# A change to a kernel

A Trainium2 kernel in raw Bass. Each change is traced through the code before it is run; then its result is given, and at the end why.

## The inputs

From the reference program:

~~~python
D_MODEL = 1024
BATCH = 1
SEQ = 512
DEPTH = 1
DEC_BATCH = 8
DEC_SEQ = 1
PAST_LEN = 1024
PAGE_SIZE = 128
N_GROUPS = 3
GROUP_WINDOWS = (128, 512, 2048)
GROUP_DILATIONS = (1, 4, 16)
HEADS_PER_GROUP = 8
HEAD_DIM = 64
ATTN_WIDTH = HEADS_PER_GROUP * HEAD_DIM
QKV_WIDTH = N_GROUPS * ATTN_WIDTH
CONV_CH = D_MODEL
CONV_WIDTH = 31
D_FF = 4 * D_MODEL
BLOCK = 128
IN_WIDTH = 3 * QKV_WIDTH + 2 * CONV_CH + 2 * D_MODEL
EPS = 1e-6
ATTN_SCALE = 1.0 / math.sqrt(HEAD_DIM)
kernel_name = "dilated_swa_conformer_conv_gated_hybrid_step"
_drawn_inputs = setup_inputs
def setup_inputs(seed: int = 0) -> dict:
    key = jax.random.key(seed)
    ks = jax.random.split(key, 24)
    f32 = jnp.float32
    nrm = lambda k, shape, scale: jax.random.normal(k, shape, f32) * scale
    inp = {}
    inp['x_prompt'] = nrm(ks[0], (BATCH, SEQ, D_MODEL), 1.0)
    inp['x_sample'] = nrm(ks[1], (DEC_BATCH, DEC_SEQ, D_MODEL), 1.0)
    for g in range(N_GROUPS):
        lb = min(GROUP_WINDOWS[g], PAST_LEN)
        shape = (DEPTH, DEC_BATCH, lb, HEADS_PER_GROUP, HEAD_DIM)
        inp['cache_k%d' % (g + 1)] = nrm(ks[2 + 2 * g], shape, 1.0)
        inp['cache_v%d' % (g + 1)] = nrm(ks[3 + 2 * g], shape, 1.0)
    inp['state_conv'] = nrm(ks[8], (DEPTH, DEC_BATCH, CONV_WIDTH - 1, CONV_CH), 0.5)
    inp['norm1_g'] = 1.0 + nrm(ks[9], (DEPTH, D_MODEL), 0.05)
    inp['w_in'] = nrm(ks[10], (DEPTH, D_MODEL, IN_WIDTH), D_MODEL ** -0.5)
    inp['q_norm_g'] = 1.0 + nrm(ks[11], (DEPTH, N_GROUPS, HEAD_DIM), 0.05)
    inp['k_norm_g'] = 1.0 + nrm(ks[12], (DEPTH, N_GROUPS, HEAD_DIM), 0.05)
    inp['conv_w'] = nrm(ks[13], (DEPTH, CONV_WIDTH, CONV_CH), CONV_WIDTH ** -0.5)
    inp['conv_b'] = nrm(ks[14], (DEPTH, CONV_CH), 0.01)
    inp['conv_ln_g'] = 1.0 + nrm(ks[15], (DEPTH, CONV_CH), 0.05)
    inp['conv_ln_b'] = nrm(ks[16], (DEPTH, CONV_CH), 0.01)
    inp['w_attn_out'] = nrm(ks[17], (DEPTH, ATTN_WIDTH, D_MODEL), ATTN_WIDTH ** -0.5)
    inp['w_conv_out'] = nrm(ks[18], (DEPTH, CONV_CH, D_MODEL), CONV_CH ** -0.5)
    inp['w_o'] = nrm(ks[19], (DEPTH, D_MODEL, D_MODEL), D_MODEL ** -0.5)
    inp['norm2_g'] = 1.0 + nrm(ks[20], (DEPTH, D_MODEL), 0.05)
    inp['w_ff1'] = nrm(ks[21], (DEPTH, D_MODEL, D_FF), D_MODEL ** -0.5)
    inp['w_ff2'] = nrm(ks[22], (DEPTH, D_FF, D_MODEL), D_FF ** -0.5)
    return inp
def setup_inputs(seed=0):
    import zlib
    import numpy as np
    out = dict(_drawn_inputs(seed))
    spreads = {}
    factors = {'q_norm_g': 8.0, 'conv_b': 8.0, 'conv_ln_g': 2.84, 'conv_ln_b': 8.0}
    for name, (base, spread) in spreads.items():
        noise = np.random.default_rng([zlib.crc32(name.encode()), seed]).standard_normal(out[name].shape)
        drawn = base * np.exp(spread * noise) if base else spread * noise
        out[name] = __import__('jax').numpy.asarray(drawn.astype(out[name].dtype))
    for name, factor in factors.items():
        out[name] = (out[name] * factor).astype(out[name].dtype)
    return out
~~~

## The kernel

This version passes the check below. Parts that the changes do not touch are left out, as marked.

~~~python
from contextlib import ExitStack
import concourse.bass as bass
from concourse import mybir
F32 = mybir.dt.float32
F32R = mybir.dt.float32r
I32 = mybir.dt.int32
ALU = mybir.AluOpType
ACT = mybir.ActivationFunctionType
AX = mybir.AxisListType
P = 128
D = 1024
KT = D // P
TP = 512
NB = TP // P
TS = 8
T = TP + TS
HT = T // 2
G = 3
# ... lines 19 to 21 left out
CW = 31
DFF = 4096
EPS = 1e-6
NEG = -1e30
LOWEST = -3e38
DIL = (1, 4, 16)
# ... lines 28 to 32 left out
COL_GB = COL_GA + D
COL_GATE_A = COL_GB + D
COL_GATE_C = COL_GATE_A + D
U_GLU = 0
U_QKV = U_GLU + 16
PER_T = 9 + 2
U_CGATE = U_QKV + 4 * PER_T
U_COUT = U_CGATE + 8
U_AOUT = U_COUT + 8
U_WO = U_AOUT + 4
U_FF = U_WO + 8
# ... lines 44 to 49 stand in the diff
    cuts, at = [], 0
    for slot in range(17):
        n = 2 if slot == 0 else 3
        cuts.append(taps[at:at + n])
        at += n
    assert at >= len(taps)
    return cuts
def build_step(nc, x_prompt, x_sample, cache_k1, cache_v1, cache_k2, cache_v2, cache_k3, cache_v3,
               state_conv, norm1_g, w_in, q_norm_g, k_norm_g, conv_w, conv_b, conv_ln_g, conv_ln_b,
               w_attn_out, w_conv_out, w_o, norm2_g, w_ff1, w_ff2,
               y_prompt, y_sample, pk1, pv1, pk2, pv2, pk3, pv3, p_conv,
# ... lines 61 to 67 left out
    with ctx:
        def sem(name):
            return ctx.enter_context(nc.semaphore(name))
        BASE = 16512
        def place(name, shape, dt, at):
            size = 4
            for n in shape[1:]:
                size *= n
            at = (at + 31) // 32 * 32
            return nc.alloc_sbuf_tensor_at(name, shape, dt, offset=BASE + at), at + size
        pos = 0
        x_high, pos = place("x_high", [P, KT, T], F32R, pos)
        x_low, pos = place("x_low", [P, KT, T], F32R, pos)
        w_raw0, pos = place("w_raw0", [P, KT, P], F32, pos)
        w_raw1, pos = place("w_raw1", [P, KT, P], F32, pos)
        w_high0, pos = place("w_high0", [P, KT, P], F32R, pos)
        w_high1, pos = place("w_high1", [P, KT, P], F32R, pos)
        w_low0, pos = place("w_low0", [P, KT, P], F32R, pos)
        w_low1, pos = place("w_low1", [P, KT, P], F32R, pos)
        w_raw, w_high, w_low = (w_raw0, w_raw1), (w_high0, w_high1), (w_low0, w_low1)
        ident, pos = place("ident", [P, P], F32, pos)
        ones, pos = place("ones", [P, P], F32, pos)
        head_ones, pos = place("head_ones", [P, P], F32, pos)
        mask, pos = place("mask", [P, G, TP], F32, pos)
        dist, pos = place("dist", [P, P], I32, pos)
        dist_mod, pos = place("dist_mod", [P, P], I32, pos)
        mod_mask, pos = place("mod_mask", [P, P], F32, pos)
        qk_gain, pos = place("qk_gain", [P, 6], F32, pos)
        NCV = CW + 4
        chan, pos = place("chan", [P, KT, NCV], F32, pos)
        C_BIAS, C_LNG, C_LNB, C_N2 = CW, CW + 1, CW + 2, CW + 3
        eps_col, pos = place("eps_col", [P, 1], F32, pos)
        credit, pos = place("credit", [P, 8], F32, pos)
        s_small, pos = place("s_small", [P, 16], F32, pos)
# ... lines 102 to 107 stand in the diff
        UW = CW - 1 + T
        U0 = pos
        u_in, pos = place("u_in", [P, KT, UW], F32, pos)
        conv, pos = place("conv", [P, KT, T], F32, pos)
        attn, pos = place("attn", [P, 4, T], F32, pos)
        QR = pos
        at = QR
        x_tok, at = place("x_tok", [P, 5, D], F32, at)
        gain1, at = place("gain1", [P, D], F32, at)
        junk, at = place("junk", [P, D], F32, at)
        xn_tok, at = place("xn_tok", [P, 2, D], F32, at)
        chan_rows, at = place("chan_rows", [NCV, D], F32, at)
        state_rows, at = place("state_rows", [120, 2, D], F32, at)
# ... lines 121 to 125 left out
        k_tok, at = place("k_tok", [P, NB, G, P], F32, at)
# ... lines 127 to 132 left out
        gate_stage = glu_sig
        GEND = at
        state, at = place("state", [P, KT, TS, CW - 1], F32, at)
        assert at <= 212863 - 64, at
        c_high, _ = place("c_high", [P, KT, T], F32R, U0)
        at = QR
        c_low, at = place("c_low", [P, KT, T], F32R, at)
        KB = at
        kbuf, at = place("kbuf", [P, TS, AW], F32, at)
        qbuf, at = place("qbuf", [P, TS, AW], F32, at)
        _, at2 = place("x_tok2_", [P, 5, D], F32, KB)
# ... lines 144 to 165 left out
        o_high = nc.alloc_sbuf_tensor_at("o_high", [P, 4, T], F32R, offset=BASE + U0 + 4 * KT * UW)
        o_low = nc.alloc_sbuf_tensor_at("o_low", [P, 4, T], F32R, offset=BASE + U0 + 4 * KT * UW + 16 * T)
# ... lines 168 to 176 left out
        assert at <= GA - 4 * KT * T, (at, GA)
        y_feat, at = place("y_feat", [P, 2, T], F32, GA + 4 * T * 8)
        y_tok, at = place("y_tok", [P, 2, NB, P], F32, at)
        ys_tok, at = place("ys_tok", [TS, 2, P], F32, at)
        assert at <= 212863 - 64, at
        ps = ctx.enter_context(nc.psum_tensor("ps", [P, 8, 512], F32))
        def pair(n):
            return ps[:, 2 * n:2 * n + 2, 0:HT]
        def halves(a):
            return a.rearrange("p (h c) -> p h c", h=2)
        gate_rows = nc.dram_tensor("gate_rows", [P, KT, T], F32).ap()
        scratch = nc.dram_tensor("new_qkv", [3, TS, G, AW], F32).ap()
        raw_full = [sem("raw_full0"), sem("raw_full1")]
        cast_done = sem("cast_done")
# ... lines 191 to 197 stand in the diff
        qkg_in = sem("qkg_in")
        consts = sem("consts")
        pool_c = sem("pool_c")
        dve_c = sem("dve_c")
        mask_done = sem("mask_done")
        x_sq = sem("x_sq")
        x_var = sem("x_var")
        x_sd = sem("x_sd")
        x_rs = sem("x_rs")
# ... lines 207 to 213 left out
        state_done = sem("state_done")
# ... lines 215 to 217 left out
        sconv = sem("sconv")
        sq_done = sem("sq_done")
        tb_full = sem("tb_full")
        tb_free = sem("tb_free")
# ... lines 222 to 234 left out
        rows_free = sem("rows_free")
# ... lines 236 to 249 left out
        gate_copied = sem("gate_copied")
# ... lines 251 to 275 left out
        s_out = sem("s_out")
# ... lines 277 to 287 left out
        hid_done = sem("hid_done")
        hid_hi = sem("hid_hi")
        hid_lo = sem("hid_lo")
# ... lines 291 to 296 stand in the diff
        new_rows = sem("new_rows")
        win = w_in[0].rearrange("(k p) n -> p k n", p=P)
        wao = w_attn_out[0].rearrange("(k p) n -> p k n", p=P)
        wco = w_conv_out[0].rearrange("(k p) n -> p k n", p=P)
        wo = w_o[0].rearrange("(k p) n -> p k n", p=P)
        wf1 = w_ff1[0].rearrange("(k p) n -> p k n", p=P)
        wf2 = w_ff2[0].rearrange("(q k p) n -> q p k n", q=4, p=P)
# ... lines 304 to 311 stand in the diff
                sp.dma_start(w_raw[a % 2][:, :, :] if dst is None else dst, src).then_inc(raw_full[a % 2], 16)
            def copy_rows(g, which, b):
                src = rows((cache_k, cache_v)[which][g])
# ... lines 315 to 317 left out
                sp.dma_start(dst[bass.ds(b, 1), 0:n, :], src[bass.ds(b, 1), skip:skip + n, :]).then_inc(copies, 16)
            for u in range(2):
                load(u, 0, 0, win[:, :, COL_GA + u * D:COL_GA + u * D + P])
            sp.dma_start(chan_rows[0:CW, :], conv_w[0]).then_inc(chan_in, 16)
            for r, vec in ((C_BIAS, conv_b), (C_LNG, conv_ln_g), (C_LNB, conv_ln_b), (C_N2, norm2_g)):
                sp.dma_start(chan_rows[r:r + 1, :], vec).then_inc(chan_in, 16)
            sp.dma_start(state_rows[:, :, :], state_conv[0].rearrange("(h b) r c -> (b r) h c", h=2)).then_inc(state_in, 16)
# ... lines 325 to 345 left out
            with sp.Fori(0, 2) as it:
                for j in range(4):
                    load(U_COUT + j, 4, it, wco[:, :, bass.ds(it * 4 * P + j * P, P)])
            with sp.Fori(0, 2) as it:
                for j in range(2):
                    load(U_AOUT + j, 2, it, wao[:, :, bass.ds(it * 4 * P + j * 2 * P, 2 * P)],
                         w_raw[j][:, :, :].rearrange("p k n -> p (k n)").rearrange("p (k n) -> p k n", k=4))
            with sp.Fori(0, 2) as it:
                for j in range(4):
                    load(U_WO + j, 4, it, wo[:, :, bass.ds(it * 4 * P + j * P, P)])
            for c in range(2):
                with sp.Fori(0, 4) as it:
                    for j in range(4):
                        load(U_FF + 32 * c + j, 4, it, wf1[:, :, bass.ds(it * 4 * P + 16 * c * P + j * P, P)])
                    copy_rows(2, 0, it + 4 * c)
                with sp.Fori(0, 4) as it:
# ... lines 362 to 367 stand in the diff
            sp.wait_ge(kv_stored, 16 * 6 * 4)
# ... lines 369 to 375 stand in the diff
            tb = [0]
            def bank():
                n = tb[0]
                tb[0] += 1
                pe.wait_ge(tb_free, cnt(TB_PER_T, n + 1))
                return 6 + n % 2
            def project(i):
                if i < 2:
                    pe.wait_ge(o_norm, cnt(8, 2))
                elif i == 2:
                    pe.wait_ge(gate_copied, cnt(2, 2))
# ... lines 387 to 399 stand in the diff
                    mm = pe.matmul(ps[:, bank(), 0:HT], head_ones[:, :], square[:, i % 2, h * HT:(h + 1) * HT], start=True, stop=True)
                mm.then_inc(tb_full, 2)
            def kv_transposes(src):
                nb = bank()
                for blk in range(NB):
                    mm = pe.transpose(ps[:, nb, blk * P:(blk + 1) * P], src[:, blk * P:(blk + 1) * P], ident[:, :])
                mm.then_inc(tb_full, 1)
            def new_transposes(srcs):
                nb = bank()
                for g in range(G):
                    mm = pe.transpose(ps[0:TS, nb, g * P:(g + 1) * P], srcs[:, g, TP:T], ident[:, :])
                mm.then_inc(tb_full, 1)
            def score(j):
                hh, b = j // 4, j % 4
                hp = slice(hh * E, (hh + 1) * E)
                if j:
                    pe.wait_ge(exp_done, cnt(8, j))
# ... lines 417 to 425 left out
            def attend(j):
# ... lines 427 to 429 left out
                pe.wait_ge(exp_done, cnt(8, j + 1))
# ... lines 431 to 434 left out
                        mm = pe.transpose(ps[:, nb, n * P:(n + 1) * P], probs[:, j % 2, c0:c0 + P], ident[:, :])
                    mm.then_inc(tb_full, 1)
# ... lines 437 to 443 stand in the diff
                    if gi + 2 < len(groups):
                        turn(gi + 2)
                    for n, (g, kb) in enumerate(groups[gi]):
                        c0 = (4 * gi + n) * P
# ... lines 448 to 457 stand in the diff
                project(i)
                if 1 <= i <= 6:
                    sums(i - 1)
            for i in (3, 4):
                if i == 3:
                    pe.wait_ge(norm_done, cnt(6, 5))
                kv_transposes(qk[:, i, :])
            project(8)
            pe.wait_ge(norm_done, cnt(6, 6))
            kv_transposes(qk[:, 5, :])
            pe.wait_ge(v_done, cnt(3, 2))
# ... lines 469 to 471 left out
            new_transposes(qk[:, 0:G, :])
            pe.wait_ge(v_done, cnt(3, 3))
# ... lines 474 to 479 stand in the diff
                    score(j + 1)
                attend(j)
            pe.wait_ge(o_norm, cnt(8, 8 + 2))
            nb = bank()
# ... lines 484 to 490 stand in the diff
                if not part:
                    pe.wait_ge(split_done, at_(a + 1 + 2, b, it))
                wh, wl = w_high[a % 2], w_low[a % 2]
                nk = KT
                if cols is not None:
                    nk = 4
                    wh = wh[:, :, :].rearrange("p k n -> p (k n)").rearrange("p (k n) -> p k n", k=4)
                    wl = wl[:, :, :].rearrange("p k n -> p (k n)").rearrange("p (k n) -> p k n", k=4)
                for k in (range(nk) if part is None else (part,)):
                    if ready is not None:
                        ready(k)
                    n0 = 0 if cols is None else cols
                    for n, (w, x) in enumerate(((wh, high), (wh, low), (wl, high))):
                        for h in range(2):
                            mm = pe.matmul(out[:, h, :], w[:, k, n0:n0 + P], x[:, k0 + k, h * HT:(h + 1) * HT],
                                           start=(first and k == 0 and n == 0), stop=(last and k == nk - 1 and n == 2))
                return mm
# ... lines 508 to 541 left out
            def tile(n, b, it):
                pe.wait_ge(tile_free, at_(n + 1, b, it))
                return pair(n % 2)
# ... lines 545 to 564 left out
            for j in range(8):
                unit(U_COUT + j, 0, 0, tile(8 + j, 0, 0), c_high, c_low,
                     ready=(lambda k: pe.wait_ge(c_low_done, k + 1)) if j == 0 else None).then_inc(unit_done, 1)
# ... lines 568 to 585 left out
            pe.wait_ge(ln_rs, 1)
            for ct in range(4):
                for b in range(TS):
# ... lines 589 to 602 stand in the diff
                for b in range(NB):
                    mm = pe.transpose(ps[:, 4 + k % 3, b * P:(b + 1) * P], x_tok2[:, b, k * P:(k + 1) * P], ident[:, :])
                mm.then_inc(xt_full, 1)
            for k in range(KT):
                mm = pe.transpose(ps[:, 7, k * TS:(k + 1) * TS], x_tok2[0:TS, NB, k * P:(k + 1) * P], ident[0:TS, 0:TS])
            mm.then_inc(xt_full, 1)
            with pe.Fori(0, 2) as it:
                for j in range(4):
                    unit(U_WO + j, 4, it, tile(24 + j, 4, it), c_high, c_low,
                         ready=(lambda k: pe.wait_ge(m_low, k + 1)) if j == 0 else None).then_inc(unit_done, 1)
            for c in range(2):
                base = U_FF + 32 * c
                tiles = 32 + 24 * c
                if c == 0:
                    for j in range(4):
                        unit(base + j, 0, 0, tile(tiles + j, 0, 0), x_high, x_low,
                             ready=(lambda k: pe.wait_ge(hn_low, k + 1)) if j == 0 else None).then_inc(unit_done, 1)
# ... lines 620 to 662 left out
        def ln_silu(act, k):
            act.wait_ge(ln_scaled, k + 1)
            act.activation(conv[:, k, :], conv[:, k, :], ACT.Silu, scale=chan[:, k, C_LNG:C_LNG + 1],
                           bias=chan[:, k, C_LNB:C_LNB + 1]).then_inc(silu_done, 1)
            act.wait_ge(silu_done, k + 1)
            act.activation(c_high[:, k, :], conv[:, k, :], ACT.Copy).then_inc(c_high_done, 1)
        def act_pair(act, cast, done, tt, t2):
            def cnt(per_t, n):
                return at_(per_t * t2 + n, 2 * per_t, tt)
            def next_cast(i):
                cast(U_QKV + PER_T * t2 + i + 2, 2 * PER_T, tt)
            tb = [0]
            def copy_bank(dst, np_, ncols, view=None):
                n = tb[0]
                tb[0] += 1
                act.wait_ge(tb_full, cnt(TB_PER_T, n + 1))
                src = ps[0:np_, 6 + n % 2, 0:ncols]
                if view:
                    src = src.rearrange("p (b c) -> p b c", c=P)
                return act.activation(dst, src, ACT.Copy)
            def root(i):
                tb[0] += 2
                act.wait_ge(tb_full, cnt(TB_PER_T, tb[0]))
                act.activation(halves(rstd[:, i % 2, :]), ps[:, 6:8, 0:HT], ACT.Ln, scale=1.0 / E, bias=eps_col[:, :]).then_inc(tb_free, 2)
# ... lines 687 to 692 stand in the diff
                    act.activation(halves(square[:, i % 2, :]), pair(i % 3), ACT.Square).then_inc(sq_done, 1)
                else:
                    act.activation(halves(v_feat[:, i - 6, :]), pair(i % 3), ACT.Copy).then_inc(v_done, 1)
                if 1 <= i <= 6:
# ... lines 697 to 705 stand in the diff
            copy_bank(new_tok[:, 0, :, :], TS, G * P, True).then_inc(tb_free, 1)
            copy_bank(v_tok[:, :, 2, :], P, 512, True).then_inc(tb_free, 1)
            copy_bank(new_tok[:, 1, :, :], TS, G * P, True).then_inc(tb_free, 1)
            copy_bank(new_tok[:, 2, :, :], TS, G * P, True).then_inc(tb_free, 1)
            def exponent(j):
                b = j % 4
                act.wait_ge(max_done, cnt(8, j + 1))
# ... lines 713 to 720 left out
            for j in range(8):
                b = j % 4
                n = (min(b, 1) + 1) + 2 * (b + 1)
                for c0 in range(0, n, 4):
                    m = min(4, n - c0)
# ... lines 726 to 734 stand in the diff
        def _(act):
            def cast(a, b, it):
                act.wait_ge(raw_full[a % 2], at_(16 * (a // 2 + 1), 8 * b, it))
                act.wait_ge(unit_done, at_(a + 1, b, it))
# ... lines 739 to 754 stand in the diff
            act.activation(chan[:, :, :], ps[:, 3, 0:KT * NCV], ACT.Copy).then_inc(chan_done, 1)
            for i in range(5):
                n = P if i < NB else TS
                act.wait_ge(x_tr, i + 1)
                act.activation(x_high[:, :, i * P:i * P + n],
                               ps[:, 2 * (i % 2):2 * (i % 2) + 2, :].rearrange("p h (k c) -> p (h k) c", k=4)[:, :, 0:n],
                               ACT.Copy).then_inc(x_high_done, 1)
            act.wait_ge(state_tr, 1)
            act.activation(state[:, :, :, :].rearrange("p (h k) b r -> p h (k b r)", h=4), ps[:, 4:8, 0:480], ACT.Copy).then_inc(state_done, 1)
            with act.Fori(0, 4) as it:
                for j in range(4):
                    cast(U_GLU + j + 2, 4, it)
                    if j % 2:
                        done(U_GLU + j, 4, it)
                        act.wait_ge(u_done, at_(j // 2 + 1, 2, it))
                        act.activation(halves(glu_sig[:, j // 2, :]), pair(j), ACT.Sigmoid).then_inc(glu_sig_done, 1)
# ... lines 771 to 867 left out
        def x_part(dve, i):
            n = P if i < NB else TS
            dve.wait_ge(x_high_done, i + 1)
            dve.tensor_tensor(x_low[:, :, i * P:i * P + n],
                              ps[:, 2 * (i % 2):2 * (i % 2) + 2, :].rearrange("p h (k c) -> p (h k) c", k=4)[:, :, 0:n],
                              x_high[:, :, i * P:i * P + n].bitcast(F32), ALU.subtract).then_inc(x_low_done, 1)
# ... lines 874 to 896 left out
        def dve_pair(dve, split, tt, t2):
            def cnt(per_t, n):
                return at_(per_t * t2 + n, 2 * per_t, tt)
# ... lines 900 to 902 left out
            def taps(slot):
                for tile, k in cuts[slot]:
                    n = tt * 4 + 2 * t2 + tile
                    before = at_(8 * GLU_TAPS + per_t * t2 + made[0] - 1, 2 * per_t, tt)
                    tap(dve, n, k, before)
                    made[0] += 1
            def norm(i):
                dve.wait_ge(rs_done, cnt(6, i + 1))
                dve.scalar_tensor_tensor(halves(qk[:, i, :]), pair(i % 3), qk_gain[:, i:i + 1], halves(rstd[:, i % 2, :]),
                                         ALU.mult, ALU.mult).then_inc(norm_done, 1)
            for i in range(9):
# ... lines 914 to 920 stand in the diff
                dve.memset(job_sum[:, j % 2, 0:3], 0.0)
                for g in range(G):
                    n = (min(b, 1) + 1 if g == 0 else b + 1) * P
                    dve.tensor_tensor_reduce(ps[:, g, 512 - n:512], ps[:, g, 512 - n:512], mask[:, g, 512 - n:512], 1.0,
                                             LOWEST, ALU.add, ALU.max, job_max[:, j % 2, g:g + 1]).then_inc(masked, 1)
                dve.wait_ge(masked, cnt(24, 3 * j + 3))
                dve.tensor_reduce(job_max[:, j % 2, 3:4], job_max[:, j % 2, 0:3], AX.X, ALU.max, negate=True).then_inc(max_done, 1)
            def finish(j):
                dve.wait_ge(exp_done, cnt(8, j + 1))
                dve.tensor_reduce(job_sum[:, j % 2, 3:4], job_sum[:, j % 2, 0:3], AX.X, ALU.add).then_inc(sum_done, 1)
                dve.wait_ge(sum_done, cnt(8, j + 1))
                dve.reciprocal(job_sum[:, j % 2, 3:4], job_sum[:, j % 2, 3:4]).then_inc(rsum_done, 1)
                dve.wait_ge(rsum_done, cnt(8, j + 1))
                dve.wait_ge(o_done, cnt(8, j + 1))
# ... lines 935 to 947 stand in the diff
                dve.wait_ge(cast_done, at_(a + 1, b, it))
                dve.tensor_tensor(w_low[a % 2][:, :, :], w_raw[a % 2][:, :, :], w_high[a % 2][:, :, :].bitcast(F32),
                                  ALU.subtract).then_inc(split_done, 1)
            def done(a, b, it):
                dve.wait_ge(unit_done, at_(a + 1 + 2, b, it))
            for i, (s, n) in enumerate(((split_done, 2), (unit_done, 2), (tile_free, 2), (tb_free, 2),
                                        (o_norm, 2), (u_done, 2), (y_copied, 2), (rows_free, 1))):
                dve.memset(credit[:, i:i + 1], 0.0).then_inc(s, n)
            dve.memset(s_small[:, 3:4], 0.0).then_inc(gate_copied, 2)
# ... lines 957 to 985 stand in the diff
            with dve.Fori(0, 4) as it:
                for j in range(4):
                    split(U_GLU + j + 2, 4, it)
                    n = it * 2 + j // 2
                    if j % 2:
                        dve.wait_ge(glu_sig_done, at_(j // 2 + 1, 2, it))
                        dve.tensor_tensor(halves(u_in[:, bass.ds(n, 1), CW - 1:UW].rearrange("p o c -> p (o c)")), pair(j - 1),
                                          halves(glu_sig[:, j // 2, :]), ALU.mult).then_inc(u_done, 1)
                        dve.wait_ge(u_done, at_(j // 2 + 1 + 2, 2, it))
                        glu_taps(n, j // 2, 0, it)
                        if j == 3:
# ... lines 997 to 1025 stand in the diff
            for j in range(8):
                split(U_CGATE + j + 2, 0, 0)
                if j in (0, 1):
                    dve.wait_ge(mean_done, 1)
                    for k in range(4 * j, 4 * (j + 1)):
                        dve.tensor_tensor(halves(conv[:, k, :]), halves(conv[:, k, :]), ps[:, 4:6, 0:HT], ALU.subtract).then_inc(centred, 1)
                if j in (1, 2):
                    for k in range(4 * (j - 1), 4 * j):
# ... lines 1034 to 1036 left out
                        else:
                            dve.wait_ge(csq_sum, k)
                            dve.tensor_tensor(ln_sum[:, :], ln_sum[:, :], ln_sq[:, k % 4, :], ALU.add).then_inc(csq_sum, 1)
                if j == 3:
                    dve.wait_ge(ln_rs, 1)
                if j in (3, 4):
                    for k in range(4 * (j - 3), 4 * (j - 2)):
                        dve.tensor_tensor(conv[:, k, :], conv[:, k, :], ln_rstd[:, :], ALU.mult).then_inc(ln_scaled, 1)
# ... lines 1045 to 1049 left out
            for j in range(8):
                if j == 0:
                    dve.wait_ge(tile_free, 8 + 2)
                split(U_COUT + j + 2, 0, 0)
                done(U_COUT + j, 0, 0)
                gc = halves(gate_c[:, j, :])
                dve.tensor_tensor(gc, pair(j % 2), gc, ALU.mult).then_inc(tile_free, 1)
                if j == 2:
                    dve.wait_ge(s_ptc, 2)
                    dve.wait_ge(v_in[1], 16)
                    for h in range(2):
                        qh = by_head(qbuf, P, 4 * h, 4 * h + 4)
                        dve.tensor_tensor(qh, qh, prob_of(1, P, 4 * h, 4 * h + 4), ALU.mult).then_inc(v_sum, 1)
                if j in (4, 5):
                    h = j - 4
                    dve.wait_ge(v_weighted, 1)
# ... lines 1066 to 1072 stand in the diff
                    dve.tensor_tensor(qh, qh, by_head(kbuf2, SROWS[2], 0, TS), ALU.add).then_inc(v_sum, 1)
                if j == 3:
                    dve.wait_ge(o_high_done, 1)
                    dve.tensor_tensor(o_low[:, :, 0:TP], attn[:, :, 0:TP], o_high[:, :, 0:TP].bitcast(F32), ALU.subtract).then_inc(o_low_done, 1)
                if j == 0:
                    dve.wait_ge(s_tr, 1)
                    dve.reduce_max(s_small[0:64, 4:5], ps[0:64, 4, 0:SKEYS], AX.X).then_inc(s_mx, 1)
                    dve.wait_ge(s_mx, 1)
                    dve.tensor_scalar(s_small[0:64, 5:6], s_small[0:64, 4:5], -1.0, None, ALU.mult).then_inc(s_mx, 1)
                    dve.wait_ge(s_exp, 1)
                    dve.reciprocal(s_small[0:64, 7:8], s_small[0:64, 6:7]).then_inc(s_rs, 1)
                    dve.wait_ge(s_rs, 1)
                    dve.tensor_scalar(s_prob[:, :], s_prob[:, :], s_small[0:64, 7:8], None, ALU.mult).then_inc(s_pn, 1)
            dve.wait_ge(o_high_done, 2)
            dve.tensor_tensor(o_low[:, :, TP:T], attn[:, :, TP:T], o_high[:, :, TP:T].bitcast(F32), ALU.subtract).then_inc(o_low_done, 1)
            dve.wait_ge(agate_done, KT)
            with dve.Fori(0, 2) as it:
                for j in range(2):
                    split(U_AOUT + j + 2, 2, it)
                    done(U_AOUT + j, 2, it)
                    for c in range(2):
# ... lines 1094 to 1100 stand in the diff
                        dve.tensor_tensor(c_low[:, bass.ds(it * 4 + n, 1), :], gate_a[:, bass.ds(it * 4 + n, 1), :],
                                          c_high[:, bass.ds(it * 4 + n, 1), :].bitcast(F32), ALU.subtract).then_inc(m_low, 1)
            with dve.Fori(0, 2) as it:
                for j in range(4):
                    split(U_WO + j + 2, 4, it)
                    done(U_WO + j, 4, it)
                    dve.wait_ge(xt_copied, KT + 1)
                    n = bass.ds(it * 4 + j, 1)
                    dve.tensor_tensor(halves(h_feat[:, n, :].rearrange("p o c -> p (o c)")), pair(j % 2),
                                      halves(x_feat[:, n, :].rearrange("p o c -> p (o c)")), ALU.add).then_inc(tile_free, 1)
                    dve.wait_ge(tile_free, at_(24 + j + 1 + 2, 4, it))
                    dve.wait_ge(hn_high, at_(j + 1, 4, it))
                    dve.scalar_tensor_tensor(x_low[:, n, :].rearrange("p o c -> p (o c)"), h_feat[:, n, :].rearrange("p o c -> p (o c)"),
                                             chan[:, n, C_N2:C_N2 + 1].rearrange("p o c -> p (o c)"),
                                             x_high[:, n, :].bitcast(F32).rearrange("p o c -> p (o c)"), ALU.mult, ALU.subtract).then_inc(hn_low, 1)
# ... lines 1116 to 1155 left out
        def _(pool):
# ... lines 1157 to 1267 left out
            pool.tensor_tensor(vb, vb, prob_of(0, P, 0, TS), ALU.mult).then_inc(v_weighted, 1)
# ... lines 1269 to 1271 left out
            pool.tensor_tensor(vb, vb, prob_of(2, SROWS[2], 0, TS), ALU.mult).then_inc(v_weighted, 1)
# ... lines 1273 to 1275 left out
            pool.dma_start(x_tok2[:, 0:NB, :], x_prompt[0].rearrange("(b p) d -> p b d", p=P)).then_inc(x2_in, 16)
            pool.dma_start(x_tok2[0:TS, NB, :], x_sample.rearrange("b s d -> (b s) d")).then_inc(x2_in, 16)
            for n in range(KT):
                pool.wait_ge(tile_free, 16 + n + 1 + 2)
                pool.tensor_tensor(gate_a[:, n, :], gate_a[:, n, :], gate_c[:, n, :], ALU.add).then_inc(merged, 1)
            for k in range(KT):
                pool.wait_ge(hsq_done, k + 1)
                if k == 0:
                    pool.tensor_copy(h_ss[:, :], h_sq[:, 0, :]).then_inc(hss_sum, 1)
                else:
                    pool.wait_ge(hss_sum, k + 2)
# ... lines 1287 to 1293 stand in the diff
                pool.dma_start(ys[:, n * P:(n + 1) * P], ys_tok[:, n % 2, :]).then_inc(y_out[n % 2], 16)
def at_(a, b=0, it=0):
    return a + b * it if b else a
_INS = ['x_prompt', 'x_sample', 'cache_k1', 'cache_v1', 'cache_k2', 'cache_v2', 'cache_k3', 'cache_v3', 'state_conv',
        'norm1_g', 'w_in', 'q_norm_g', 'k_norm_g', 'conv_w', 'conv_b', 'conv_ln_g', 'conv_ln_b', 'w_attn_out',
        'w_conv_out', 'w_o', 'norm2_g', 'w_ff1', 'w_ff2']
_OUTS = [(1, TP, D), (TS, 1, D),
         (1, 1, 128, HEADS, E), (1, 1, 128, HEADS, E), (1, 1, TP, HEADS, E), (1, 1, TP, HEADS, E),
         (1, 1, TP, HEADS, E), (1, 1, TP, HEADS, E), (1, 1, CW - 1, D),
         (1, TS, 128, HEADS, E), (1, TS, 128, HEADS, E), (1, TS, 512, HEADS, E), (1, TS, 512, HEADS, E),
         (1, TS, 1025, HEADS, E), (1, TS, 1025, HEADS, E), (1, TS, CW - 1, D)]
# ... lines 1305 to 1320 left out
~~~

## The check

Each version is built for the chip and then run in the instruction-level simulator with its race detector on. The run must end, and the outputs must be finite and agree with the reference within bounds. A version can fail by a data race, a semaphore race, a deadlock, NaN or inf, wrong values, a read of memory that it has not written, or a refusal by the build. The simulator fills memory that was never written with NaN and refuses most reads of bytes that still belong to an earlier tile.

## Change 1, to the kernel above

~~~diff
--- before.py
+++ after.py
@@ -44,6 +44,8 @@
 UNITS = U_FF + 64
 GLU_TAPS = 8
 SLOT_TAPS = 3
+GATE_PARTS = ((1, 1), (1, 1), (1, 0), (1, 0), (1, 1), (1, 0), (1, 0), (1, 1))
+GATE_JOB = (1, 7)
 TB_PER_T = 38
 def conv_schedule():
     taps = [(tile, tap) for tap in range(GLU_TAPS, CW) for tile in range(2)]
@@ -102,6 +104,7 @@
         pool_mark, pos = place("pool_mark", [P, 2], F32, pos)
         x_ss, pos = place("x_ss", [P, 5], F32, pos)
         x_rstd, pos = place("x_rstd", [P, 5], F32, pos)
+        x_rinv, pos = place("x_rinv", [P, 5], F32, pos)
         job_max, pos = place("job_max", [P, 2, 4], F32, pos)
         job_sum, pos = place("job_sum", [P, 2, 4], F32, pos)
         pos = (pos + 31) // 32 * 32
@@ -191,7 +194,7 @@
         split_done = sem("split_done")
         unit_done = sem("unit_done")
         tile_free = sem("tile_free")
-        x_in = sem("x_in")
+        x_in = [sem("x_in%d" % i) for i in range(5)]
         gain_in = sem("gain_in")
         chan_in = sem("chan_in")
         state_in = sem("state_in")
@@ -291,6 +294,7 @@
         y_tr = sem("y_tr")
         y_copied = sem("y_copied")
         y_half = sem("y_half")
+        y_last = sem("y_last")
         y_out = [sem("y_out0"), sem("y_out1")]
         copies = sem("copies")
         conv_out = sem("conv_out")
@@ -304,8 +308,9 @@
         block = ctx.enter_context(nc.Block())
         @block.sync
         def _(sp):
-            sp.dma_start(x_tok[:, 0:NB, :], x_prompt[0].rearrange("(b p) d -> p b d", p=P)).then_inc(x_in, 16)
-            sp.dma_start(x_tok[0:TS, NB, :], x_sample.rearrange("b s d -> (b s) d")).then_inc(x_in, 16)
+            for b in range(NB):
+                sp.dma_start(x_tok[:, b, :], x_prompt[0, b * P:(b + 1) * P, :]).then_inc(x_in[b], 16)
+            sp.dma_start(x_tok[0:TS, NB, :], x_sample.rearrange("b s d -> (b s) d")).then_inc(x_in[NB], 16)
             sp.dma_start(gain1[:, :], norm1_g.to_broadcast([P, D])).then_inc(gain_in, 16)
             def load(a, b, it, src, dst=None):
                 sp.wait_ge(split_done, at_(a + 1, b, it))
@@ -362,6 +367,14 @@
                     for j in range(4):
                         load(U_FF + 32 * c + 16 + j, 4, it,
                              wf2[2 * c + j % 2][:, :, bass.ds(it * 2 * P + (j // 2) * P, P)])
+            yp = y_prompt[0].rearrange("(b p) d -> p b d", p=P)
+            ys = y_sample.rearrange("b s d -> (b s) d")
+            for n in (6, 7):
+                sp.wait_ge(y_half, n + 1)
+                sp.dma_start(yp[:, :, n * P:(n + 1) * P], y_tok[:, n % 2, :, :]).then_inc(y_last, 16)
+                sp.wait_ge(y_copied, n + 1 + 2)
+                sp.dma_start(ys[:, n * P:(n + 1) * P], ys_tok[:, n % 2, :]).then_inc(y_last, 16)
+            sp.wait_ge(y_last, 16 * 4)
             sp.wait_ge(copies, 16 * 48)
             sp.wait_ge(new_rows, 16 * 7)
             sp.wait_ge(conv_out, 16 * 2)
@@ -369,7 +382,7 @@
             sp.wait_ge(new_stored, 16 * 3 * 4)
             sp.wait_ge(gates_stored, 16 * 4)
             for slot in range(2):
-                sp.wait_ge(y_out[slot], 16 * 2 * 4)
+                sp.wait_ge(y_out[slot], 16 * 2 * 3)
         def qkv_pair(pe, unit, tt, t2):
             def cnt(per_t, n):
                 return at_(per_t * t2 + n, 2 * per_t, tt)
@@ -387,13 +400,16 @@
                 else:
                     pe.wait_ge(norm_done, cnt(6, i - 2))
                 unit(U_QKV + PER_T * t2 + i, 2 * PER_T, tt, pair(i % 3), x_high, x_low).then_inc(unit_done, 1)
-            def gate_part(j, second):
-                k = 2 * (j % 4) + second
-                if k == 0:
-                    pe.wait_ge(gate_copied, cnt(2, j // 4 + 2))
-                mm = unit(U_QKV + PER_T * t2 + 9 + j // 4, 2 * PER_T, tt, pair(2), x_high, x_low, part=k)
-                if k == KT - 1:
-                    mm.then_inc(unit_done, 1)
+            gate_at = [0]
+            def gate_parts(count):
+                for _ in range(count):
+                    f, k = gate_at[0] // KT, gate_at[0] % KT
+                    gate_at[0] += 1
+                    if k == 0:
+                        pe.wait_ge(gate_copied, cnt(2, f + 2))
+                    mm = unit(U_QKV + PER_T * t2 + 9 + f, 2 * PER_T, tt, pair(2), x_high, x_low, part=k)
+                    if k == KT - 1:
+                        mm.then_inc(unit_done, 1)
             def sums(i):
                 pe.wait_ge(sq_done, cnt(6, i + 1))
                 for h in range(2):
@@ -437,7 +453,7 @@
                 base = tb[0]
                 for gi in range(min(2, len(groups))):
                     turn(gi)
-                gate_part(j, 0)
+                gate_parts(GATE_PARTS[j][0])
                 pe.wait_ge(o_norm, cnt(8, j + 2))
                 for gi in range(len(groups)):
                     pe.wait_ge(tb_free, cnt(TB_PER_T, base + gi + 1 + 2))
@@ -448,10 +464,10 @@
                         mm = pe.matmul(ps[:, 3, 0:E], probs_t[:, j % 2, c0:c0 + P], v_tok[:, kb, g, hh * E:(hh + 1) * E],
                                        start=(gi == 0 and n == 0), stop=(4 * gi + n == len(bl) - 1))
                     if gi == 0 and len(groups) > 1:
-                        gate_part(j, 1)
+                        gate_parts(GATE_PARTS[j][1])
                 mm.then_inc(o_done, 1)
                 if len(groups) == 1:
-                    gate_part(j, 1)
+                    gate_parts(GATE_PARTS[j][1])
             for i in range(8):
                 if i == 2:
                     pe.wait_ge(u_done, 8 + 2)
@@ -474,6 +490,7 @@
             kv_transposes(v_feat[:, 2, :])
             new_transposes(qk[:, G:2 * G, :])
             new_transposes(v_feat[:, :, :])
+            gate_parts(4)
             pe.wait_ge(tb_free, cnt(TB_PER_T, 19 + 2))
             for j in range(8):
                 if j < 7:
@@ -484,7 +501,7 @@
             for b in range(NB):
                 mm = pe.transpose(ps[:, nb, b * P:(b + 1) * P], o_tok[:, b, :], ident[:, :])
             mm.then_inc(tb_full, 1)
-            assert tb[0] == TB_PER_T, tb
+            assert tb[0] == TB_PER_T and gate_at[0] == 2 * KT
         @block.tensor
         def _(pe):
             def unit(a, b, it, out, high, low, ready=None, k0=0, first=True, last=True, cols=None, part=None):
@@ -589,14 +606,18 @@
                     mm = pe.matmul(ps[:, 6, ct * TS + b:ct * TS + b + 1], qbuf[:, b, ct * P:(ct + 1) * P], ones[:, 0:1],
                                    start=True, stop=True)
             mm.then_inc(s_pv, 1)
+            pe.wait_ge(tile_free, 16 + 2)
+            pe.wait_ge(s_out, 1)
             with pe.Fori(0, 2) as it:
                 for j in range(2):
                     for c in range(2):
-                        mm = unit(U_AOUT + j, 2, it, tile(16 + 2 * j + c, 4, it), o_high, o_low, cols=c * P,
+                        n = 2 * j + c
+                        pe.wait_ge(tile_free, at_(16 + n - 1, 4, it))
+                        mm = unit(U_AOUT + j, 2, it, pair(n), o_high, o_low, cols=c * P,
                                   ready=(lambda k: pe.wait_ge(o_low_done, 2)) if j == 0 and c == 0 else None)
                     mm.then_inc(unit_done, 1)
             pe.wait_ge(x2_in, 32)
-            pe.wait_ge(s_out, 1)
+            pe.wait_ge(tile_free, 24 + 2)
             for k in range(KT):
                 if k >= 3:
                     pe.wait_ge(xt_copied, k - 2)
@@ -687,6 +708,10 @@
                 act.wait_ge(tb_free, cnt(TB_PER_T, tb[0] + 2))
                 act.activation(rstd[:, i % 2, :], rstd[:, i % 2, :], ACT.Exp, scale=-0.5).then_inc(rs_done, 1)
             for i in range(9):
+                if i == 8:
+                    act.wait_ge(rows_free, cnt(1, 1))
+                    copy_bank(k_tok[:, :, 0, :], P, 512, True).then_inc(tb_free, 1)
+                    copy_bank(k_tok[:, :, 1, :], P, 512, True).then_inc(tb_free, 1)
                 next_cast(i)
                 done(U_QKV + PER_T * t2 + i, 2 * PER_T, tt)
                 if i < 6:
@@ -697,9 +722,6 @@
                     if i >= 3:
                         act.wait_ge(norm_done, cnt(6, i - 2))
                     root(i - 1)
-            act.wait_ge(rows_free, cnt(1, 1))
-            copy_bank(k_tok[:, :, 0, :], P, 512, True).then_inc(tb_free, 1)
-            copy_bank(k_tok[:, :, 1, :], P, 512, True).then_inc(tb_free, 1)
             copy_bank(k_tok[:, :, 2, :], P, 512, True).then_inc(tb_free, 1)
             copy_bank(v_tok[:, :, 0, :], P, 512, True).then_inc(tb_free, 1)
             copy_bank(v_tok[:, :, 1, :], P, 512, True).then_inc(tb_free, 1)
@@ -726,9 +748,10 @@
                     copy_bank(probs_t[:, j % 2, c0 * P:(c0 + m) * P], P, m * P).then_inc(tb_free, 1)
                 if j + 1 < 8:
                     exponent(j + 1)
-                if j % 4 == 3:
-                    next_cast(9 + j // 4)
-                    act.activation(halves(gate_stage[:, j // 4, :]), pair(2), ACT.Copy).then_inc(gate_copied, 1)
+                if j in GATE_JOB:
+                    f = GATE_JOB.index(j)
+                    next_cast(9 + f)
+                    act.activation(halves(gate_stage[:, f, :]), pair(2), ACT.Copy).then_inc(gate_copied, 1)
             copy_bank(attn[:, bass.ds(tt * 2 + t2, 1), 0:TP].rearrange("p o c -> p (o c)"), P, 512).then_inc(tb_free, 1)
             assert tb[0] == TB_PER_T, tb
         @block.scalar
@@ -739,16 +762,19 @@
                 act.activation(w_high[a % 2][:, :, :], w_raw[a % 2][:, :, :], ACT.Copy).then_inc(cast_done, 1)
             def done(a, b, it):
                 act.wait_ge(unit_done, at_(a + 1 + 2, b, it))
-            act.wait_ge(x_in, 32)
             act.wait_ge(consts, 1)
             act.wait_ge(dve_c, 1)
             for i in range(5):
                 n = P if i < NB else TS
+                act.wait_ge(x_in[i], 16)
                 if i:
                     act.wait_ge(x_sq, i)
                 act.activation(junk[0:n, :], x_tok[0:n, i, :], ACT.Square, accum_out=x_ss[0:n, i:i + 1]).then_inc(x_sq, 1)
-            act.wait_ge(x_var, 1)
-            act.activation(x_rstd[:, :], x_rstd[:, :], ACT.Sqrt).then_inc(x_sd, 1)
+                if i:
+                    act.wait_ge(x_var, i)
+                    act.activation(x_rstd[:, i - 1:i], x_rstd[:, i - 1:i], ACT.Sqrt).then_inc(x_sd, 1)
+            act.wait_ge(x_var, 5)
+            act.activation(x_rstd[:, 4:5], x_rstd[:, 4:5], ACT.Sqrt).then_inc(x_sd, 1)
             cast(0, 0, 0)
             cast(1, 0, 0)
             act.wait_ge(chan_tr, 1)
@@ -914,7 +940,8 @@
                 split(U_QKV + PER_T * t2 + i + 2, 2 * PER_T, tt)
                 if 1 <= i <= 6:
                     norm(i - 1)
-                taps(i)
+                if i < 8:
+                    taps(i)
             def maximum(j):
                 b = j % 4
                 dve.wait_ge(scores, cnt(8, j + 1))
@@ -935,13 +962,14 @@
                 dve.tensor_scalar(o_tok[:, j % 4, (j // 4) * E:(j // 4 + 1) * E], ps[:, 3, 0:E], job_sum[:, j % 2, 3:4],
                                   None, ALU.mult).then_inc(o_norm, 1)
             maximum(0)
+            taps(8)
             for j in range(8):
                 if j + 1 < 8:
                     maximum(j + 1)
                 taps(9 + j)
                 finish(j)
-                if j % 4 == 3:
-                    split(U_QKV + PER_T * t2 + 9 + j // 4 + 2, 2 * PER_T, tt)
+                if j in GATE_JOB:
+                    split(U_QKV + PER_T * t2 + 9 + GATE_JOB.index(j) + 2, 2 * PER_T, tt)
         @block.vector
         def _(dve):
             def split(a, b, it):
@@ -957,29 +985,58 @@
             dve.memset(s_small[:, 0:1], 0.0).then_inc(hid_done, 2)
             dve.memset(s_small[:, 1:2], 0.0).then_inc(hss_sum, 2)
             dve.memset(x_ss[:, :], 1.0).then_inc(dve_c, 1)
-            dve.wait_ge(x_sq, 5)
             dve.wait_ge(dve_c, 1)
-            dve.tensor_scalar(x_rstd[:, :], x_ss[:, :], 1.0 / D, EPS, ALU.mult, ALU.add).then_inc(x_var, 1)
-            dve.wait_ge(x_sd, 1)
-            dve.reciprocal(x_ss[:, :], x_rstd[:, :]).then_inc(x_rs, 1)
-            dve.wait_ge(x_rs, 1)
-            dve.wait_ge(gain_in, 16)
-            for i in range(5):
+            def x_variance(i):
+                dve.wait_ge(x_sq, i + 1)
+                dve.tensor_scalar(x_rstd[:, i:i + 1], x_ss[:, i:i + 1], 1.0 / D, EPS, ALU.mult, ALU.add).then_inc(x_var, 1)
+            def x_scale(i):
                 n = P if i < NB else TS
                 if i >= 2:
                     dve.wait_ge(x_tr, i - 1)
-                dve.scalar_tensor_tensor(xn_tok[0:n, i % 2, :], x_tok[0:n, i, :], x_ss[0:n, i:i + 1], gain1[0:n, :],
+                dve.scalar_tensor_tensor(xn_tok[0:n, i % 2, :], x_tok[0:n, i, :], x_rinv[0:n, i:i + 1], gain1[0:n, :],
                                          ALU.mult, ALU.mult).then_inc(x_scaled, 1)
-                if i == 1:
+            x_variance(0)
+            for i in range(5):
+                if i + 1 < 5:
+                    x_variance(i + 1)
+                dve.wait_ge(x_sd, i + 1)
+                dve.reciprocal(x_rinv[:, i:i + 1], x_rstd[:, i:i + 1]).then_inc(x_rs, 1)
+                if i == 0:
+                    dve.wait_ge(gain_in, 16)
+                if i < 2:
+                    dve.wait_ge(x_rs, i + 1)
+                    x_scale(i)
+            dve.wait_ge(x_rs, 5)
+            for i in range(2, 5):
+                x_scale(i)
+                if i == 2:
                     split(0, 0, 0)
                     split(1, 0, 0)
-                if i >= 1:
-                    x_part(dve, i - 1)
+                x_part(dve, i - 2)
+            x_part(dve, 3)
             x_part(dve, 4)
             dve.wait_ge(qkg_in, 16 * 12)
             dve.tensor_scalar(qk_gain[:, 0:G], qk_gain[:, 0:G], E ** -0.5, None, ALU.mult).then_inc(mask_done, 1)
             dve.wait_ge(chan_done, 1)
             dve.wait_ge(pool_c, 11)
+            n = 1
+            for g in (1, 2):
+                dve.tensor_scalar(dist_mod[:, :], dist[:, :], DIL[g] - 1, None, ALU.bitwise_and).then_inc(mask_done, 1)
+                dve.wait_ge(mask_done, n + 1)
+                dve.tensor_scalar(mod_mask[:, :], dist_mod[:, :], 0.0, NEG, ALU.is_gt, ALU.mult).then_inc(mask_done, 1)
+                dve.wait_ge(mask_done, n + 2)
+                dve.tensor_copy(mask[:, g, 0:3 * P].rearrange("p (b c) -> p b c", b=3), bass.AP(mod_mask, 0, [[P, P], [0, 3], [1, P]])).then_inc(mask_done, 1)
+                dve.tensor_tensor(mask[:, g, 3 * P:4 * P], mod_mask[:, :], mask[:, 0, 3 * P:4 * P], ALU.min).then_inc(mask_done, 1)
+                n += 4
+                dve.wait_ge(mask_done, n)
+            dve.wait_ge(state_done, 1)
+            sc = conv[:, :, TP:T]
+            taps_b = bass.AP(chan, 0, [[KT * NCV, P], [NCV, KT], [0, TS], [1, CW - 1]])
+            last_b = bass.AP(chan, CW - 1, [[KT * NCV, P], [NCV, KT], [0, TS]])
+            bias_b = bass.AP(chan, C_BIAS, [[KT * NCV, P], [NCV, KT], [0, TS]])
+            dve.tensor_tensor(state[:, :, :, :], state[:, :, :, :], taps_b, ALU.mult).then_inc(sconv, 1)
+            dve.wait_ge(sconv, 1)
+            dve.tensor_reduce(sc, state[:, :, :, :], AX.X, ALU.add).then_inc(sconv, 1)
             def glu_taps(n, second, part, it):
                 for k in range(part * GLU_TAPS // 2, (part + 1) * GLU_TAPS // 2):
                     tap(dve, n, k, at_(second * GLU_TAPS + k, 2 * GLU_TAPS, it))
@@ -997,29 +1054,11 @@
                             glu_taps(n, 1, 1, it)
                     elif j == 2:
                         glu_taps(it * 2, 0, 1, it)
-            dve.wait_ge(state_done, 1)
-            sc = conv[:, :, TP:T]
-            taps_b = bass.AP(chan, 0, [[KT * NCV, P], [NCV, KT], [0, TS], [1, CW - 1]])
-            last_b = bass.AP(chan, CW - 1, [[KT * NCV, P], [NCV, KT], [0, TS]])
-            bias_b = bass.AP(chan, C_BIAS, [[KT * NCV, P], [NCV, KT], [0, TS]])
-            dve.tensor_tensor(state[:, :, :, :], state[:, :, :, :], taps_b, ALU.mult).then_inc(sconv, 1)
-            dve.wait_ge(sconv, 1)
-            dve.tensor_reduce(sc, state[:, :, :, :], AX.X, ALU.add).then_inc(sconv, 1)
             dve.tensor_tensor(glu_sig[:, 0, 0:64].rearrange("p (k b) -> p k b", k=KT), u_in[:, :, CW - 1 + TP:UW], last_b, ALU.mult).then_inc(sconv, 1)
             dve.wait_ge(sconv, 3)
             dve.tensor_tensor(sc, sc, glu_sig[:, 0, 0:64].rearrange("p (k b) -> p k b", k=KT), ALU.add).then_inc(sconv, 1)
             dve.wait_ge(sconv, 4)
             dve.tensor_tensor(sc, sc, bias_b, ALU.add).then_inc(sconv, 1)
-            n = 1
-            for g in (1, 2):
-                dve.tensor_scalar(dist_mod[:, :], dist[:, :], DIL[g] - 1, None, ALU.bitwise_and).then_inc(mask_done, 1)
-                dve.wait_ge(mask_done, n + 1)
-                dve.tensor_scalar(mod_mask[:, :], dist_mod[:, :], 0.0, NEG, ALU.is_gt, ALU.mult).then_inc(mask_done, 1)
-                dve.wait_ge(mask_done, n + 2)
-                dve.tensor_copy(mask[:, g, 0:3 * P].rearrange("p (b c) -> p b c", b=3), bass.AP(mod_mask, 0, [[P, P], [0, 3], [1, P]])).then_inc(mask_done, 1)
-                dve.tensor_tensor(mask[:, g, 3 * P:4 * P], mod_mask[:, :], mask[:, 0, 3 * P:4 * P], ALU.min).then_inc(mask_done, 1)
-                n += 4
-                dve.wait_ge(mask_done, n)
             with dve.Fori(0, 2) as tt:
                 for t2 in range(2):
                     dve_pair(dve, split, tt, t2)
@@ -1066,7 +1105,7 @@
                     dve.wait_ge(v_sum, 2)
                     qh = by_head(qbuf, P, 4 * h, 4 * h + 4)
                     dve.tensor_tensor(qh, qh, by_head(kbuf, P, 4 * h, 4 * h + 4), ALU.add).then_inc(v_sum, 1)
-                if j == 7:
+                if j == 6:
                     dve.wait_ge(v_weighted, 2)
                     dve.wait_ge(v_sum, 4)
                     qh = by_head(qbuf, SROWS[2], 0, TS)
@@ -1094,7 +1133,7 @@
                         n = 2 * j + c
                         ga3 = gate_a[:, bass.ds(it * 4 + n, 1), :]
                         ga = halves(ga3.rearrange("p o c -> p (o c)"))
-                        dve.tensor_tensor(ga, pair(c), ga, ALU.mult).then_inc(tile_free, 1)
+                        dve.tensor_tensor(ga, pair(n), ga, ALU.mult).then_inc(tile_free, 1)
                     for c in range(2):
                         n = 2 * j + c
                         dve.wait_ge(m_high, at_(n + 1, 4, it))
@@ -1287,7 +1326,7 @@
                     pool.tensor_tensor(h_ss[:, :], h_ss[:, :], h_sq[:, k % 2, :], ALU.add).then_inc(hss_sum, 1)
             yp = y_prompt[0].rearrange("(b p) d -> p b d", p=P)
             ys = y_sample.rearrange("b s d -> (b s) d")
-            for n in range(8):
+            for n in range(6):
                 pool.wait_ge(y_half, n + 1)
                 pool.wait_ge(y_copied, n + 1 + 2)
                 pool.dma_start(yp[:, :, n * P:(n + 1) * P], y_tok[:, n % 2, :, :]).then_inc(y_out[n % 2], 16)
~~~

### Trace

**Step 1. The hunks in order.**
- Constants GATE_PARTS and GATE_JOB.
- New [P,5] tensor x_rinv.
- x_in becomes five semaphores; new y_last.
- SP loads x in five DMAs; SP stores y columns 6 and 7; the final y_out wait drops to 16*2*3.
- PE: gate_parts replaces gate_part (pair(2), banks 4 and 5), with gate_parts(4) before the job loop.
- PE: the attention output projection uses pair(0..3), all eight banks, with new tile_free and s_out waits; the x2 transposes wait tile_free 26.
- ACT: two k_tok copies move to i == 8; gate copies move to jobs 1 and 7; the x statistics go per column.
- DVE: taps(8) after maximum(0); splits at jobs 1 and 7; x statistics per tile; mask and state work before the GLU loop; a v_sum step from j 7 to 6; pair(c) becomes pair(n).
- Pool stores y for n below 6.

**Step 2. Space for x_rinv.** 20 bytes are padded to 32, and job_max and job_sum keep their alignment, so everything after moves by 32 bytes. The total to `212863 - 64` needs omitted placements and cannot be formed.

**Step 3. x statistics.** Can ACT and DVE block each other?
- ACT: square 0; square 1, x_var 1, sqrt 0; square 2, x_var 2, sqrt 1; on to square 4, x_var 4, sqrt 3, x_var 5, sqrt 4.
- DVE: variance 0 (x_sq 1), variance 1 (x_sq 2), x_sd 1, reciprocal 0, scale 0; variance 2 (x_sq 3), x_sd 2, reciprocal 1, scale 1; variance 3 (x_sq 4), x_sd 3; variance 4 (x_sq 5), x_sd 4; x_sd 5.

Square 4 follows x_var 3, which is variance 2, and that needs only x_sq 3. Nothing circles. Column 4 is read on 128 partitions though ACT writes 8; `dve.memset(x_ss[:, :], 1.0)` supplies the rest, and ACT waits dve_c.

The Vector engine's same-engine read-after-write is unsafe without a semaphore, as the Trainium skill's Vector engine page states. Scales 0 and 1 wait x_rs 1 and 2, the others `dve.wait_ge(x_rs, 5)`. DVE's x_tok reads follow x_in[i] through ACT's x_sd.

**Step 4. Scale, transpose and x_part order.** x_scale(2) waits x_tr 1, then the splits and x_part(0). x_scale(3) waits x_tr 2, then x_part(1). x_scale(4) waits x_tr 3; transpose 2 reuses banks 0 and 1 and so needs low part 0, already issued. ACT's casts 0 and 1 need unit_done 1 and 2, which are credits. PE's own lines are left out, but the producers precede their waiters. xn_tok slot 0 is rewritten only after x_tr 1.

**Step 5. Mask and state moved early.** The mask code needs dist, mask[:, 0] and pool_c 11, waited just above. mask_done is 1 after qk_gain, so n = 1 still holds and each group adds 4, to 9. For state, state_done comes from ACT after five x_high copies; DVE has issued every x_part and splits 0 and 1 by then. Could GLU taps now overwrite conv[:, :, TP:T]? The tap body is left out. Taps from 8 up already ran after this write in the passing order, so those leave it alone; taps 0 to 7 go through the same function.

**Step 6. Gate slices.** Four come first (f 0, k 0..3). Job 0 reaches 6, job 1 reaches 8, then 9, 10, 12, 13, 14 and 16. Gate 0 ends in job 1 and gate 1 in job 7, matching GATE_JOB and `gate_at[0] == 2 * KT`.

Is pair(2) free at the early four? project(8) wrote it, ACT copies it to v_feat[:, 2] with v_done 3, and PE waits `v_done, cnt(3, 3)` earlier. The previous pair's gate is covered by gate_copied cnt(2, 2). Unit 9's split is DVE's at i = 7.

Job 1: ACT's next_cast(9) is unit 11 and waits for unit 9, whose last slice PE issues after group 0 of attend(1). DVE's finish(1), then split 11, wait on earlier work. In job 2, k = 0 of unit 10 waits gate_copied 3 (first pair), given at the end of ACT's job 1; exponent(2) precedes that copy. Jobs 0 and 4 have three blocks and one group, and take the `len(groups) == 1` branch.

**Step 7. gate_stage reuse.** ACT rewrites slot 0 in job 1 of the next pair, earlier than job 3. Which line holds it until the old DMA has read the slot? The visible candidate is rows_free, which ACT waits at i == 8, before job 1. What Pool waits before raising it is left out, so this stays unproved. Within the ACT queue no visible guard lies between jobs 1 and 3.

**Step 8. k_tok copies at i == 8.** Roots consume twelve bank turns by i = 6; the copies take 12 and 13, matching PE's transposes of qk 3 and 4, issued before project(8). PE needs norm_done 5, which comes from root(4). The later qk 5 transpose needs 13 banks freed, and now gets them sooner. DVE's split 10 at i = 8 needs only next_cast(8) after them.

**Step 9. taps(8).** Slot order 0 to 16 and made[0] are preserved. maximum(0) needs scores, not taps.

**Step 10. Eight-bank projection.** For it = 1, tile t = 16+4it+n last shared pair(n) with t-4, freed at tile_free t-4+1+2 = 15+4it+n; the code waits exactly `at_(16 + n - 1, 4, it)`. For it = 1, n = 0 that is 19, meaning tile 16 is read. Entry waits 18, meaning COUT's eight tiles are read. Banks 4 to 6 last held decode work: s_out follows the reading of bank 6, and the earlier score and probability banks feed it. Layer-norm reads end before ln_rs. The PSUM page makes a same-bank overlap of two engines an error; DVE's pair(n) matches PE's pair(n).

At the end `tile_free, 24 + 2` clears banks 4 to 7 before x2 transposes. DVE's products wait on m_high between them; its producer's order against xt copies lies in omitted lines. WO's tile wait 25 is then already met.

**Step 11. v_sum at j == 6.** j 2 gives 2, j 4 and 5 give 4, so `v_sum, 4` holds. If DVE pauses there, PE can still issue COUT unit 7: it needs tile_free 16, given by j = 5, and split 7, also at j = 5. So PE's decode work is not trapped.

**Step 12. y tail.** Pool's n = 0, 2, 4 give y_out[0] 96, and 1, 3, 5 give y_out[1] 96, which are the final waits and also what slots 6 and 7 would need. SP's four DMAs give y_last 64. SP starts the prompt store on y_half alone. Is y_tok complete then? The incrementing copies are left out; y_half for y_tok and y_copied for ys_tok fits the two waits, but no printed line proves it.

**Step 13. Weighing.** Every counted wait agrees, and no printed cycle appears. The open places are y_half's meaning, rows_free covering gate stores, and ACT's order around xt copies. The riskiest new access is PE's write of pair(2) and pair(3) in the output projection, closed by `pe.wait_ge(s_out, 1)` and the four-tile wait. The forecast is a pass, with a data race as the likeliest alternative.

Verdict before the run: it passes the check (chance of passing: 77 in 100).

### Result

The version passed the check.

## Why change 1 passed

A near version deadlocked:

~~~text
DeadlockException: Deadlock detected!
simulate(): machine quiescent with 29 timeline(s) still parked — deadlock:
  core 0 I-10251: parked on SemWait { wait: SyncWait { sync_type: semaphore, id: 134, ant_name: Some("sconv"), wait_mode: sem_ge_imm, wait_value: Some(5), wait_reg: None }, receive_overhead_ns: 35 }
  core 0 I-147: parked on SemWait { wait: SyncWait { sync_type: semaphore, id: 103, ant_name: Some("split_done"), wait_mode: sem_ge_imm, wait_value: Some(3), wait_reg: None }, receive_overhead_ns: 0 }
[cut]
~~~

From that version to this one:

~~~diff
--- before.py
+++ after.py
@@ -990,22 +990,29 @@
                 dve.wait_ge(x_sq, i + 1)
                 dve.tensor_scalar(x_rstd[:, i:i + 1], x_ss[:, i:i + 1], 1.0 / D, EPS, ALU.mult, ALU.add).then_inc(x_var, 1)
+            def x_scale(i):
+                n = P if i < NB else TS
+                if i >= 2:
+                    dve.wait_ge(x_tr, i - 1)
+                dve.scalar_tensor_tensor(xn_tok[0:n, i % 2, :], x_tok[0:n, i, :], x_rinv[0:n, i:i + 1], gain1[0:n, :],
+                                         ALU.mult, ALU.mult).then_inc(x_scaled, 1)
             x_variance(0)
-            dve.wait_ge(gain_in, 16)
             for i in range(5):
-                n = P if i < NB else TS
                 if i + 1 < 5:
                     x_variance(i + 1)
                 dve.wait_ge(x_sd, i + 1)
                 dve.reciprocal(x_rinv[:, i:i + 1], x_rstd[:, i:i + 1]).then_inc(x_rs, 1)
-                dve.wait_ge(x_rs, i + 1)
-                if i >= 2:
-                    dve.wait_ge(x_tr, i - 1)
-                dve.scalar_tensor_tensor(xn_tok[0:n, i % 2, :], x_tok[0:n, i, :], x_rinv[0:n, i:i + 1], gain1[0:n, :],
-                                         ALU.mult, ALU.mult).then_inc(x_scaled, 1)
-                if i == 1:
+                if i == 0:
+                    dve.wait_ge(gain_in, 16)
+                if i < 2:
+                    dve.wait_ge(x_rs, i + 1)
+                    x_scale(i)
+            dve.wait_ge(x_rs, 5)
+            for i in range(2, 5):
+                x_scale(i)
+                if i == 2:
                     split(0, 0, 0)
                     split(1, 0, 0)
-                if i >= 1:
-                    x_part(dve, i - 1)
+                x_part(dve, i - 2)
+            x_part(dve, 3)
             x_part(dve, 4)
             dve.wait_ge(qkg_in, 16 * 12)
~~~

It could most easily have broken in the Vector queue, around the first weight splits. `split(0, 0, 0)` waits `cast_done`. ACT issues `cast(0, 0, 0)` only after `act.wait_ge(x_var, 5)`, so all five `x_variance` calls must be ahead of the split. In the passing version the first loop issues them, through `x_variance(4)` at i = 3. The splits come later, in the second loop at `if i == 2:`. Scale 2's wait for `x_tr` 1 needs only tile 0, already scaled.

The near version had the splits inside the single loop at `if i == 1:`. By then only variances 0 to 2 were issued, so `x_var` could reach 3. ACT then stood at `x_var` 4, and DVE stood in `split(0, 0, 0)` ahead of `x_variance(3)`: a cycle.

The message does not name this pair. It fits: the parked `split_done` wait for 3 shows that only the credit of 2 had arrived, so no split ran. The `sconv` wait for 5 is likely a downstream consequence.

The kernel before the change was safe because one `x_var` and one `x_sd` step covered all columns before any split.

The rule comes from the code: each queue runs in order, so a producer must not stand behind a wait that needs it.

The trace in hindsight. The forecast was right. Steps 3 and 4 decided it: step 3 ran squares, variances and roots in order, and step 4 placed the splits after scale 2. Neither says outright that `split(0, 0, 0)` needs a cast behind `x_var` 5, so the closing reason is only implied. The recount agrees: 16 gate slices, `tile_free` 18 and 19, 96 per `y_out`, 64 for `y_last`. Steps 7, 10 and 12 rested partly on left-out lines (`rows_free`, decode banks, `y_half`), as did step 5's tap body and step 4's PE lines. The pass settles those doubts for the simulator only; on a chip they are not run.

To carry over. When a per-item pipeline between two in-order queues replaces one batched step, check each wait inserted mid-loop: if its producer stands on the other queue behind the whole loop's results, every item must be issued before that wait.
